# A change to a kernel

A Trainium2 kernel in Tile. Each change is traced through the code before it is run; then its result is given, and at the end why.

## The inputs

From the reference program:

~~~python
D_MODEL = 1024
BATCH = 1
SEQ = 1024
DEPTH = 1
D_MIX = D_MODEL
ATT_WIDTH = D_MIX // 2
SSD_WIDTH = D_MIX - ATT_WIDTH
HEAD_DIM = 64
N_Q_HEADS = ATT_WIDTH // HEAD_DIM
N_KV_HEADS = 2
Q_PER_KV = N_Q_HEADS // N_KV_HEADS
ROPE_AXIS_DIM = HEAD_DIM // 2
ROPE_THETA = 10000.0
Q_BLOCK = 128
GRID_W = 64
SSD_HEAD_DIM = 64
SSD_HEADS = SSD_WIDTH // SSD_HEAD_DIM
SSD_GROUPS = 2
HEADS_PER_GROUP = SSD_HEADS // SSD_GROUPS
D_STATE = 128
CONV_WIDTH = 5
CONV_CH = SSD_WIDTH + 2 * SSD_GROUPS * D_STATE
CHUNK = 128
N_DIRS = 2
D_FF = 2816
PLE_DIM = 256
N_NORMS = 4
ALPHA = (2.0 * DEPTH) ** 0.25
BETA = (8.0 * DEPTH) ** -0.25
SPLIT_SIZES = [N_Q_HEADS * HEAD_DIM, N_KV_HEADS * HEAD_DIM, N_KV_HEADS * HEAD_DIM,
               SSD_WIDTH, SSD_WIDTH, SSD_GROUPS * D_STATE, SSD_GROUPS * D_STATE,
               N_DIRS * SSD_HEADS]
IN_PROJ_WIDTH = sum(SPLIT_SIZES)
SPLIT_POINTS = [int(v) for v in np.cumsum(SPLIT_SIZES)[:-1]]
LN_EPS = 1e-5
RMS_EPS = 1e-6
~~~

## The kernel

This version passes the check below. Parts that the changes do not touch are left out, as marked.

~~~python
import math
from contextlib import ExitStack, contextmanager
import numpy as np
import concourse.bass as bass
import concourse.tile as tile
from concourse import mybir
F32 = mybir.dt.float32
F32R = mybir.dt.float32r
BF16 = mybir.dt.bfloat16
AF = mybir.ActivationFunctionType
ALU = mybir.AluOpType
AX = mybir.AxisListType
PSUM = bass.MemoryType.PSUM
DRAM = bass.MemoryType.DRAM
P = 128
S = 1024
D = 1024
NT = S // P
# ... lines 19 to 30 left out
class Layer:
    def __init__(self, ctx, tc, I, out):
        self.ctx, self.tc, self.nc, self.I, self.out = ctx, tc, tc.nc, I, out
        self.const = ctx.enter_context(tc.tile_pool(name="const", bufs=1))
# ... lines 35 to 38 left out
        self.ring = ctx.enter_context(tc.tile_pool(name="ring", bufs=10))
        self.xp = ctx.enter_context(tc.tile_pool(name="xp", bufs=1))
        nc = self.nc
        self.ident = self.const.tile([P, P], F32, name="ident")
# ... lines 43 to 58 left out
        before = {}
# ... lines 60 to 67 left out
    def behind(self, engine):
        return self.tc.issue_after(self.last(engine))
    def lo(self, out, full, hi, eng=None):
        (eng or self.nc.vector).tensor_tensor(out=out, in0=full, in1=hi.bitcast(F32), op=ALU.subtract)
    def open_raw(self, ctx, n):
        self.rp = ctx.enter_context(self.tc.tile_pool(name="rawp", bufs=n, side="right"))
# ... lines 74 to 77 left out
    def split(self, src, n=512, pool=None, eng=None):
        return self.split_into((pool or self.ring).tile([P, 2, 512], F32R, name="blk"), src, n, eng)
# ... lines 80 to 94 left out
        V = self.nc.vector
        t = self.small.tile([P, 16], F32, name="rs_t")[:, :n]
        V.tensor_tensor(out=t, in0=r, in1=r, op=ALU.mult)
        V.tensor_tensor(out=t, in0=t, in1=v, op=ALU.mult)
        V.tensor_scalar(out=t, in0=t, scalar1=-0.5, scalar2=1.5, op0=ALU.mult, op1=ALU.add)
        V.tensor_tensor(out=r, in0=r, in1=t, op=ALU.mult)
# ... lines 101 to 107 left out
    def tok(self, xT, t, ks=range(KD)):
        h, c = t // 4, slice((t % 4) * P, (t % 4 + 1) * P)
# ... lines 110 to 143 left out
    def ln_apply(self, a, k, gb, n=1):
        V = self.nc.vector
        mv, r, h, t, s = k[:, 0:2], *(k[:, i:i + 1] for i in range(3, 7))
        ms = [slice(i * (D // n), (i + 1) * (D // n)) for i in range(n)]
# ... lines 148 to 150 left out
        V.scalar_tensor_tensor(out=t, in0=r, scalar=h, in1=r, op0=ALU.mult, op1=ALU.mult)
        V.scalar_tensor_tensor(out=s, in0=t, scalar=1.5, in1=r, op0=ALU.add, op1=ALU.mult)
# ... lines 153 to 156 left out
    def to_xT(self, a, xT, t):
        nc = self.nc
        ps = self.psb().rearrange("p (k t) -> p k t", t=P)
        for k in range(KD):
            nc.tensor.transpose(out=ps[:, k], in_=a[:, k * P:(k + 1) * P], identity=self.ident)
        c = slice((t % 4) * P, (t % 4 + 1) * P)
# ... lines 163 to 174 left out
    def turn_blocks(self, X, *blocks):
        ps = self.psb().rearrange("p (u k t) -> p u k t", u=2, t=P)
        for u, (_, _, src) in enumerate(blocks):
            for k in range(4):
                self.nc.tensor.transpose(out=ps[:, u, k], in_=src[:, k * P:(k + 1) * P], identity=self.ident)
        for u, (name, t, _) in enumerate(blocks):
            self.put(X, name, slice(0, 4), slice((t % 4) * P, (t % 4 + 1) * P), ps[:, u])
# ... lines 182 to 196 left out
    def ffn_first(self, X, tmp, sg, g, between=None, mid=None, end=None):
# ... lines 198 to 210 left out
    def right_sums(self, c, i, wo):
        nc, V = self.nc, self.nc.vector
        pool = c.enter_context(self.tc.tile_pool(name=f"wsum{i}", bufs=1))
        to = [self.dram.tile([4, P, 512], F32, name=f"wT{i}_{q}") for q in range(NP)]
        lo, hi = slice(0, 512), slice(512, 1024)
# ... lines 216 to 233 left out
        def step(n):
# ... lines 235 to 237 left out
            with self.behind(mybir.EngineType.SP):
# ... lines 239 to 242 left out
    def left_factors(self, i, tmp):
        nc, V = self.nc, self.nc.vector
        hS = [self.dram.tile([7, P, 512], F32, name=f"hS{i}_{j}") for j in range(NP)]
        lo, hi = slice(0, 512), slice(512, 1024)
# ... lines 247 to 268 left out
    def ffn_rest(self, X, tmp, to, blocks, p1, sg, between=None, G=None):
        nc = self.nc
        V, G, A = nc.vector, G or nc.gpsimd, nc.scalar
        b2, b1, b3, b22, b4 = blocks
        u2, u3, p5 = (tmp.tile([P, 512], F32, name=name) for name in ("u2", "u3", "p5"))
        V.tensor_tensor(out=u2, in0=p1, in1=self.product(b2, X["T2"]), op=ALU.add)
# ... lines 275 to 277 left out
        V.tensor_tensor(out=u3, in0=u2, in1=self.product(b3, X["T3"]), op=ALU.add)
        G.tensor_tensor(out=u2, in0=u2, in1=p5, op=ALU.add)
        G.tensor_tensor(out=p5, in0=u3, in1=p5, op=ALU.add)
        V.tensor_tensor(out=u3, in0=u3, in1=self.product(b22, X["T4"]), op=ALU.add)
        V.tensor_tensor(out=sg[:, 512:], in0=u2, in1=self.product(b4, X["B22"]), op=ALU.add)
        A.activation(out=sg, in_=sg, func=AF.Silu)
        V.tensor_tensor(out=sg[:, :512], in0=sg[:, :512], in1=u3, op=ALU.mult)
        V.tensor_tensor(out=sg[:, 512:], in0=sg[:, 512:], in1=p5, op=ALU.mult)
        to(sg)
    def ffn_h(self, X, wi, tmp, store, pre=(), done=0, aside=None, mark=None):
# ... lines 288 to 308 left out
    def ring_raw(self, src):
        r = self.ring.tile([P, 1024], F32, name="blk")
        self.nc.sync.dma_start(out=r, in_=src)
        return r
    def ffn_strassen(self, c, hS, wo, wT, acc, load, hooks, last):
        nc = self.nc
        V, A = nc.vector, nc.scalar
        mp = c.enter_context(self.tc.tile_pool(name="macc", bufs=1))
        scale = 0.5 / ALPHA
        lo, hi = slice(0, 512), slice(512, 1024)
# ... lines 319 to 323 left out
        def fetch(n):
            (k, right, _), j = products[n // NP], n % NP
            raws[n] = self.ring.tile([P, 2, 512], F32, name="blk")
            nc.sync.dma_start(out=raws[n][:, 0], in_=hS[j][k])
            nc.sync.dma_start(out=raws[n][:, 1], in_=right(j))
# ... lines 329 to 351 left out
        def behind(to):
            with self.behind(mybir.EngineType.SP):
                load(*C[to])
# ... lines 355 to 357 left out
        for p, (_, _, to) in enumerate(products):
# ... lines 359 to 363 left out
            for j in range(NP):
# ... lines 365 to 370 left out
                if (p, j) in loads:
                    behind(loads[p, j])
# ... lines 373 to 375 left out
                for q in range(4):
                    cut = slice(q * P, (q + 1) * P)
# ... lines 378 to 384 left out
            with self.in_order(mybir.EngineType.DVE):
# ... lines 386 to 389 left out
    def ffn_y(self, c, i, x, hS, wo, wT, weights, after=None):
# ... lines 391 to 393 left out
        pools = [c.enter_context(tc.tile_pool(name=f"acc{i}{side}", bufs=1, side=side)) for side in ("right", "left")]
# ... lines 395 to 423 left out
        def tables():
            with self.behind(mybir.EngineType.SP):
                lnp.extend(self.load_ln(i, tp, ("s1", "s2")))
        hooks[1, 7] = [tables]
# ... lines 428 to 435 left out
        with ExitStack() as c2:
            self.ffn_strassen(c2, hS, wo, wT, acc, load, hooks, last)
        self.rp = c.enter_context(tc.tile_pool(name=f"rawy{i}", bufs=2))
        return acc, new, blocks, tp, turn
    def begin(self, pool, tmp, spare):
        nc, I = self.nc, self.I
        V, A = nc.vector, nc.scalar
        self.eD = self.dram.tile([NT, P, D], F32, name="eD")
        a = slice(0, 512)
# ... lines 445 to 448 left out
        def loaded(src):
            r, b = first.pop(0), self.ring.tile([P, 2, 512], F32R, name="blk")
# ... lines 451 to 453 left out
        def ple_unit(i, t, n):
            c = slice((t % 4) * P, (t % 4 + 1) * P)
# ... lines 456 to 459 left out
            with self.behind(mybir.EngineType.SP):
# ... lines 461 to 472 left out
        nc.sync.dma_start(out=self.ident, in_=I["ident"])
# ... lines 474 to 557 left out
    def in_proj(self, c, xT):
        nc, tc, I = self.nc, self.tc, self.I
        vpool = c.enter_context(tc.tile_pool(name="qkv", bufs=1))
        V = vpool.tile([P, NT, NKV, 2, HD], F32R, name="V")
# ... lines 562 to 566 left out
        with ExitStack() as c2:
            self.qkv_part(c2, xT)
        with ExitStack() as c2:
            self.xn_pool, wk = (c2.enter_context(tc.tile_pool(name=n, bufs=2)) for n in ("xturn", "xwork"))
            prep = self.ssd_prep(c2.enter_context(tc.tile_pool(name="prep", bufs=1)))
            self.xbc_part(c2, wk, xT, prep)
# ... lines 573 to 601 left out
    def qkv_part(self, c, xT):
        nc, tc, I = self.nc, self.tc, self.I
        Q, K, V = self.qkv
        tabs = c.enter_context(tc.tile_pool(name="tabs", bufs=1))
        wk = c.enter_context(tc.tile_pool(name="qwork", bufs=2))
        cs = tabs.tile([P, NT, HD], F32, name="cs")
        sn = tabs.tile([P, NT, HD], F32, name="sn")
        nc.sync.dma_start(out=cs, in_=I["cs"])
        nc.sync.dma_start(out=sn, in_=I["sn"])
        dtb = self.bcast(tabs, "dtb", "dt_bias", 16)
        T = {}
        def tables(nm, scale):
            w = self.bcast(tabs, f"w_{nm}", f"{nm}n", HD)
            ws = self.bcast(tabs, f"ws_{nm}", f"{nm}ns", HD)
            T1 = tabs.tile([P, NT, HD], F32, name="T1")
            T2 = tabs.tile([P, NT, HD], F32, name="T2")
# ... lines 618 to 630 left out
        def rope(v, nh, m, ss, r, nm, t):
# ... lines 632 to 636 left out
            for a in range(2):
                o = slice(a * H2, (a + 1) * H2)
                i = slice((1 - a) * H2, (2 - a) * H2)
# ... lines 640 to 652 left out
        def kv_back(t, st):
# ... lines 654 to 656 left out
            def turn():
                pt = self.pss().rearrange("p (g j t) -> p g j t", g=NKV, j=2)
                for g in range(NKV):
                    for j in range(2):
                        nc.tensor.transpose(out=pt[:, g, j], in_=kd[:, g, j].rearrange("p a d -> p (a d)").bitcast(F32), identity=self.ident)
# ... lines 662 to 666 left out
        def q_back(t, st):
# ... lines 668 to 670 left out
            def turn():
                pt = self.psb().rearrange("p (h t) -> p h t", t=P)
                qv = qs.bitcast(F32)
                for hh in range(NQ):
                    nc.tensor.transpose(out=pt[:, hh], in_=qv[:, hh].rearrange("p a d -> p (a d)"), identity=self.ident)
# ... lines 676 to 689 left out
        tables("q", HD ** -0.5)
# ... lines 691 to 695 left out
        for t in range(NT):
            ps = self.kv(t, xT)
            step(t, ps, kv_front, kv_back)
            if t == 0:
                tables("k", 1.0)
# ... lines 701 to 715 left out
    def xbc_part(self, c, wk, xT, prep):
        nc, tc, I = self.nc, self.tc, self.I
        tabs = c.enter_context(tc.tile_pool(name="xtab", bufs=1))
        cw = tabs.tile([P, 8, 6], F32, name="cw")
# ... lines 720 to 722 left out
        def conv(j, a, ps, c, n, o0, o1, first):
            if first:
                m = slice(max(c, o0), min(c + n, o1))
                nc.scalar.activation(out=a[:, m], in_=ps[:, m.start - c:m.stop - c], func=AF.Identity, bias=cw[:, j, 5:6], scale=cw[:, j, 2:3])
            for tap in (0, 1, 3, 4):
                d = tap - 2
                o = slice(max(o0, c - d), min(o1, c + n - d))
                if o.start < o.stop:
                    nc.vector.scalar_tensor_tensor(out=a[:, o], in0=ps[:, o.start + d - c:o.stop + d - c], scalar=cw[:, j, tap:tap + 1], in1=a[:, o], op0=ALU.mult, op1=ALU.add)
        for j in range(8):
# ... lines 733 to 753 left out
            if j < 6:
                xn = self.xn_pool.tile([P, NT, P], F32, name="xn_t")
                def turn(half, a=a, xn=xn, j=j):
                    pt = self.pss().rearrange("p (c t) -> p c t", t=P)
                    for q in range(4):
                        cc = half * 4 + q
                        nc.tensor.transpose(out=pt[:, q], in_=a[:, cc * P:(cc + 1) * P], identity=self.ident)
# ... lines 761 to 776 left out
    def ssd_prep(self, wk):
        nc, tc, I = self.nc, self.tc, self.I
        V = nc.vector
        N16 = NT * 16
        def tmp(nm, dt=F32):
# ... lines 782 to 784 left out
        V.tensor_scalar(out=m, in0=x, scalar1=-1.0, scalar2=None, op0=ALU.mult)
        V.tensor_tensor(out=u, in0=m, in1=x, op=ALU.max)
        nc.scalar.activation(out=u, in_=u, func=AF.Exp, scale=-1.0)
        V.tensor_scalar(out=den, in0=u, scalar1=2.0, scalar2=None, op0=ALU.add)
        V.reciprocal(den, den)
        V.tensor_tensor(out=z, in0=u, in1=den, op=ALU.mult)
        V.tensor_tensor(out=z2, in0=z, in1=z, op=ALU.mult)
        V.tensor_scalar(out=p, in0=z2, scalar1=1.0 / 19, scalar2=None, op0=ALU.mult)
        for d in (17, 15, 13, 11, 9, 7, 5, 3):
            V.scalar_tensor_tensor(out=p, in0=p, scalar=1.0 / d, in1=z2, op0=ALU.add, op1=ALU.mult)
        V.scalar_tensor_tensor(out=p, in0=p, scalar=1.0, in1=z, op0=ALU.add, op1=ALU.mult)
        V.tensor_scalar(out=m, in0=x, scalar1=0.0, scalar2=None, op0=ALU.max)
        V.scalar_tensor_tensor(out=x, in0=p, scalar=2.0, in1=m, op0=ALU.mult, op1=ALU.add)
# ... lines 798 to 821 left out
        for d in range(2):
            j = slice(d * 8, d * 8 + 8)
# ... lines 824 to 827 left out
        V.tensor_tensor(out=self.sdt, in0=self.sdt, in1=self.dt, op=ALU.mult)
# ... lines 829 to 831 left out
        for d in range(2):
            nc.tensor.matmul(pr[0:64, d * P:(d + 1) * P], lhsT=adt[:, d].rearrange("p c h -> p (c h)"), rhs=tri[:, d], start=True, stop=True)
            nc.tensor.transpose(out=pl[0:64, d * P:(d + 1) * P], in_=ldt[:, d].rearrange("p c h -> p (c h)"), identity=self.ident)
        FT = [wk.tile([64, 2, P], F32, name=f"FT{i}") for i in range(2)]
        nc.scalar.copy(out=FT[0], in_=pr[0:64, 0:256].rearrange("p (d l) -> p d l", d=2))
        V.tensor_tensor(out=FT[1], in0=FT[0], in1=pl[0:64, 0:256].rearrange("p (d l) -> p d l", d=2), op=ALU.subtract)
# ... lines 838 to 845 left out
    def attention(self, c, mixT, aside):
        nc, tc = self.nc, self.tc
        Q, K, V = self.qkv
# ... lines 849 to 858 left out
                    st[qh, hp] = dict(
                        raw=ev.tile([P, 512], F32, name="a_raw", bufs=2),
                        rsum=self.small.tile([P, 2, 4], F32, name="rsum"))
                st[qh, hp, hh] = [[p.tile([P, 4, 512], F32R, name=n) for n in names] for p, names in (
                    ((pt_pool, ("pth0", "pth1")), (pt_pool, ("ptl0", "ptl1"))),
                    ((self.xp, ("xh01", "xl01")), (self.xp, ("xh11", "xl11"))))[hh]]
            q0 = qh * 512 + qt * P
            ps = self.psb()
            for n in range(2):
                for j in range(2):
                    nc.tensor.matmul(ps[:, n * 512:(n + 1) * 512], lhsT=Q[:, h, q0:q0 + P], rhs=K[:, h // 4, j, n * 512:(n + 1) * 512], start=j == 0, stop=j == 1)
            return ps
        def softmax(i, ps):
            qh, hp, hh = units[i // 4]
            qt = i % 4
            nm = self.small.tile([P, 1], F32, name="nm")
            nc.vector.tensor_reduce(out=nm, in_=ps, axis=AX.X, op=ALU.max, negate=True)
            pr = pp.tile([P, S], F32, name="pr")
            nc.scalar.activation(out=pr, in_=ps, func=AF.Exp, bias=nm, scale=1.0, accum_out=st[qh, hp]["rsum"][:, hh, qt:qt + 1])
            st[i] = pr
        def turn(i):
            qh, hp, hh = units[i // 4]
            qt = i % 4
            pth, ptl = st[qh, hp, hh]
            pr = st.pop(i)
            los = []
            for half in range(2):
                pt = self.pss().rearrange("p (k t) -> p k t", t=P)
                for k in range(4):
                    kk = half * 4 + k
                    nc.tensor.transpose(out=pt[:, k], in_=pr[:, kk * P:(kk + 1) * P], identity=self.ident)
                hi, lo = (x[half][:, :, qt * P:(qt + 1) * P] for x in (pth, ptl))
                nc.scalar.copy(out=hi, in_=pt)
                los.append((lo, pt, hi))
            return los
        def values(u, part):
            qh, hp, hh = units[u]
            g = (hp * 2 + hh) // 4
            pth, ptl = st[qh, hp, hh]
            if part == 0:
                st["po"] = self.pss()
            po = st["po"]
            for k in (2 * part, 2 * part + 1):
                vw = V[:, k, g].rearrange("p a d -> p (a d)")
                nc.tensor.matmul(po, lhsT=vw, rhs=pth[k // 4][:, k % 4], start=k == 0, stop=False)
                nc.tensor.matmul(po, lhsT=vw, rhs=ptl[k // 4][:, k % 4], start=False, stop=k == KD - 1)
            if part < 3:
                return
            del st[qh, hp, hh]
            raw, rsum = st[qh, hp]["raw"], st[qh, hp]["rsum"]
            tmp = ev.tile([64, 512], F32, name="a_tmp")
            nc.scalar.copy(out=tmp, in_=po[64:128])
            nc.vector.tensor_tensor(out=raw[hh * 64:(hh + 1) * 64], in0=po[0:64], in1=tmp, op=ALU.add)
            if hh:
                rinv = self.small.tile([P, 2, 4], F32, name="rinv")
                nc.vector.reciprocal(rinv, rsum)
                rx = ev.tile([P, 4, 2, 64], F32, name="rx")
                nc.gpsimd.tensor_copy(rx, rinv.rearrange("p h q -> p q h").unsqueeze(3).broadcast_to([P, 4, 2, 64]))
                st["norm"] = (qh, hp, rx, raw)
        def normalise():
            if "norm" not in st:
                return
            qh, hp, rx, raw = st.pop("norm")
            R = self.pss()
            for qt in range(4):
                nc.tensor.matmul(R[:, qt * P:(qt + 1) * P], lhsT=rx[:, qt].rearrange("p h d -> p (h d)"), rhs=self.ident, start=True, stop=True)
            nc.vector.tensor_tensor(out=raw, in0=raw, in1=R, op=ALU.mult)
            hi, lo = (x[:, hp] for x in mixT[qh][0])
            nc.gpsimd.tensor_copy(hi, raw)
            nc.gpsimd.tensor_tensor(out=lo, in0=raw, in1=hi.bitcast(F32), op=ALU.subtract)
        n = 4 * len(units)
        for i in range(n + 8):
            ps = scores(i) if i < n else None
            los = turn(i - 2) if 2 <= i < n + 2 else []
            if 6 <= i < n + 6:
                values((i - 6) // 4, (i - 6) % 4)
            if (i - 6) % 4 == 1:
                normalise()
            if ps is not None:
                softmax(i, ps)
# ... lines 939 to 945 stand in the diff
        xb = ld.tile([P, 768], F32, name="xb")
        self.nc.sync.dma_start(out=xb, in_=self.xbn[ch])
        bc = ld.tile([P, 4, P], F32, name="bc")
        self.nc.sync.dma_start(out=bc, in_=self.bcT[:, :, ch * P:(ch + 1) * P])
        return xb, bc
    @staticmethod
    def heads(ap):
        return ap.rearrange("p (h d) -> p h d", d=HD)
    @staticmethod
    def per_head(small):
        return small.unsqueeze(2).broadcast_to([P, 8, HD])
    def scale_heads(self, out, src, small):
        for h in range(8):
            o = slice(h * HD, (h + 1) * HD)
            self.nc.scalar.activation(out=out[:, o], in_=src[:, o], func=AF.Identity, scale=small[:, h:h + 1])
    def offdiag(self, pool, state, d, ch, bc, y):
        nc = self.nc
        po = self.pss()
        for g in range(2):
            nc.tensor.matmul(po[:, g * 256:(g + 1) * 256], lhsT=bc[:, 2 + g], rhs=state[:, g * 256:(g + 1) * 256], start=True, stop=True)
        t_ = pool.tile([P, 512], F32, name="toff")
        nc.vector.tensor_tensor(out=self.heads(t_), in0=self.heads(po), in1=self.per_head(self.eF[:, ch, d * 8:d * 8 + 8]), op=ALU.mult)
        nc.vector.tensor_tensor(out=y, in0=y, in1=t_, op=ALU.add)
    def next_state(self, pool, state, d, ch, xb):
        nc = self.nc
        xs = pool.tile([P, 512], F32, name="xs")
        self.scale_heads(xs, xb, self.sdt[:, ch, d * 8:d * 8 + 8])
        pS = self.pss()
        for g in range(2):
            nc.tensor.matmul(pS[:, g * 256:(g + 1) * 256], lhsT=xb[:, 512 + g * P:512 + (g + 1) * P], rhs=xs[:, g * 256:(g + 1) * 256], start=True, stop=True)
        new = pool.tile([P, 512], F32, name="state")
        if state is None:
            nc.vector.tensor_copy(new, pS)
        else:
            self.scale_heads(new, state, self.cd[:, ch, d * 8:d * 8 + 8])
            nc.vector.tensor_tensor(out=new, in0=new, in1=pS, op=ALU.add)
        return new
# ... lines 983 to 997 stand in the diff
            for i in range(3):
# ... lines 999 to 1017 stand in the diff
        ep = c.enter_context(tc.tile_pool(name="sexp", bufs=2))
        two = c.enter_context(tc.tile_pool(name="stwo", bufs=2))
        self.accr = c.enter_context(tc.tile_pool(name="accr", bufs=2))
        LT, RT, mask, idb, dsk = self.LT, self.RT, self.mask, self.idb, self.dsk
        for ch in (NT - 1, NT - 2):
            loaded[ch] = self.chunk(ch)
        def front(ch):
            if ch > 1:
                loaded[ch - 2] = self.chunk(ch - 2)
            xb, bc = loaded[ch]
            rt = RT[ch % 2]
            if ch < NT - 2:
                self.rows(ch)
            E = []
            for d in range(2):
                pD = self.psb()
                for n in range(2):
                    o = pD[:, n * 512:(n + 1) * 512]
                    nc.tensor.matmul(o, lhsT=idb, rhs=mask[:, d].unsqueeze(1).broadcast_to([P, 4, P]), start=True, stop=False)
                    nc.tensor.matmul(o, lhsT=LT[d][:, ch], rhs=rt[:, n * 4:n * 4 + 4], start=False, stop=True)
                e = ep.tile([P, 8, P], F32, name=("Ef", "Eb")[d], bufs=2 + d)
                nc.scalar.activation(out=e.rearrange("p a b -> p (a b)"), in_=pD, func=AF.Exp)
                E.append(e)
            pcb = self.pss()
            for g in range(2):
                nc.tensor.matmul(pcb[:, g * P:(g + 1) * P], lhsT=bc[:, g], rhs=bc[:, 2 + g], start=True, stop=True)
            cb = two.tile([P, 2, P], F32, name="cb")
            nc.scalar.copy(out=cb, in_=pcb[:, :256].rearrange("p (g l) -> p g l", g=2))
            return xb, bc, E, cb
        def mid(ch, xb, bc, E, cb):
            y = two.tile([P, 512], F32, name="y", bufs=3)
            V.tensor_tensor(out=self.heads(y), in0=self.heads(xb[:, :512]), in1=self.per_head(dsk), op=ALU.mult)
            V.tensor_tensor(out=E[1], in0=E[1], in1=E[0], op=ALU.add)
            W = E[1]
            for g in range(2):
                V.tensor_tensor(out=W[:, 4 * g:4 * g + 4], in0=W[:, 4 * g:4 * g + 4], in1=cb[:, g].unsqueeze(1).broadcast_to([P, 4, P]), op=ALU.mult)
            return W, y
        def back(ch, xb, bc, W, y):
            py = self.pss()
            for h in range(8):
                nc.tensor.matmul(py[:, h * HD:(h + 1) * HD], lhsT=W[:, h], rhs=xb[:, h * HD:(h + 1) * HD], start=True, stop=True)
            V.tensor_tensor(out=y, in0=y, in1=py, op=ALU.add)
            nc.sync.dma_start(out=self.yd[ch], in_=y)
        st = None
        F, B = {}, {}
        for i in range(NT + 2):
            ch = NT - 1 - i
            if ch >= 0:
                F[ch] = front(ch)
            if 0 <= ch + 1 < NT:
                c1 = ch + 1
                xb, bc, E, cb = F.pop(c1)
                B[c1] = (c1, xb, bc) + mid(c1, xb, bc, E, cb)
                if c1 == 0:
                    fillers.pop(i)()
                if st is not None:
                    self.offdiag(two, st, 1, c1, bc, B[c1][4])
                if c1 > 0:
                    st = self.next_state(two, st, 1, c1, xb)
            if ch + 2 < NT:
                back(*B.pop(ch + 2))
            if i in fillers:
                fillers[i]()
    def ssd_left(self, c, loaded, late, mixT, fillers):
        nc, tc = self.nc, self.tc
        V = nc.vector
        two = c.enter_context(tc.tile_pool(name="lwork", bufs=2))
        snorm = late.tile([P, 512], F32, name="snorm", bufs=1)
        nc.sync.dma_start(out=snorm, in_=self.I["ssd_norm"].broadcast_to([P, 512]))
        rest = {}
        def load(ch):
            if ch > 3:
                loaded[ch] = self.chunk(ch)
            y = two.tile([P, 512], F32, name="y2", bufs=4)
            nc.sync.dma_start(out=y, in_=self.yd[ch])
            zs = late.tile([P, 512], F32, name="zs")
            nc.sync.dma_start(out=zs, in_=self.zd[ch])
            rest[ch] = zs, y
        def turn(ch, y):
            pt = self.pss().rearrange("p (k t) -> p k t", t=P)
            for k in range(4):
                nc.tensor.transpose(out=pt[:, k], in_=y[:, k * P:(k + 1) * P], identity=self.ident)
            hi, lo = (x[:, :, (ch % 4) * P:(ch % 4 + 1) * P] for x in mixT[ch // 4][1])
# ... lines 1101 to 1105 left out
        for ch in range(NT):
# ... lines 1107 to 1124 left out
            for g in range(2):
                o = slice(g * 256, (g + 1) * 256)
# ... lines 1127 to 1135 left out
    def out_proj(self, t, half, wm, mixT, a):
        nc = self.nc
        for n in range(2):
            m = slice(n * 512, (n + 1) * 512)
            ps = self.pss()
            self.mm3(ps, [(x, (w[n][:, 0], w[n][:, 1])) for x, w in zip(self.tok(mixT, t, range(half * 4, half * 4 + 4)), wm)])
            nc.vector.scalar_tensor_tensor(out=a[:, m], in0=ps, scalar=1.0 / ALPHA, in1=a[:, m], op0=ALU.mult, op1=ALU.add)
    def gate(self, c, xT, turn, acc, wg, lnp):
        nc, tc, I = self.nc, self.tc, self.I
# ... lines 1145 to 1150 left out
        for t in range(NT):
            e = wk.tile([P, D], F32, name="ge")
            nc.sync.dma_start(out=e, in_=self.eD[t])
            blocks = [(0, 512), (512, 512)] if t < NT - 1 else [(0, 512), (512, 256), (768, 256)]
            for b, (start, size) in enumerate(blocks):
                m, cut = slice(start, start + size), slice(start % 512, start % 512 + size)
                n = start // 512
                ps = self.pss()[:, :size]
                self.mm3(ps, [(x, (w[:, 0, cut], w[:, 1, cut])) for x, w in zip(self.tok(xT, t), wg[n * 8:n * 8 + 8])])
                if b == 1:
                    turn(t + 4)
                s = wk.tile([P, 512], F32, name="gs")[:, :size]
                nc.vector.tensor_tensor(out=s, in0=ps, in1=gb[:, m], op=ALU.add)
                nc.scalar.activation(out=s, in_=s, func=AF.Sigmoid)
                nc.vector.tensor_tensor(out=s, in0=s, in1=e[:, m], op=ALU.mult)
                nc.vector.scalar_tensor_tensor(out=acc[t][:, m], in0=s, scalar=1.0 / ALPHA, in1=acc[t][:, m], op0=ALU.mult, op1=ALU.add)
            stats = self.ln_stats(acc[t], blocks[-1][1])
            if waiting:
                waiting.pop()()
            def apply(t=t, stats=stats):
                o = self.out[t * P:(t + 1) * P, :]
                self.ln_apply(*stats, lnp, 2 if t == NT - 1 else 1)
                for m in (slice(0, 512), slice(512, 1024)):
                    nc.sync.dma_start(out=o[:, m], in_=acc[t][:, m])
            waiting.append(apply)
        waiting.pop()()
    def dump(self, name, ap):
        if name in self.I.get("_dbg", {}):
            self.nc.sync.dma_start(out=self.I["_dbg"][name], in_=ap)
    def ffn_work(self, c, i, n=2):
        tc = self.tc
        one = c.enter_context(tc.tile_pool(name=f"fw{i}", bufs=1))
        out = c.enter_context(tc.tile_pool(name=f"fo{i}", bufs=3))
        class Work:
            def more(self):
                self.rest = c.enter_context(tc.tile_pool(name=f"fx{i}", bufs=1))
            def all(self):
                self.left = c.enter_context(tc.tile_pool(name=f"fl{i}", bufs=1))
            def tile(self, shape, dt, name):
                if name == "sg":
                    return out.tile(shape, dt, name=name)
                if name in ("h1", "h2"):
                    return self.left.tile(shape, dt, name=name)
                if name in ("u2", "u3", "p5", "h3"):
                    return self.rest.tile(shape, dt, name=name)
                return one.tile(shape, dt, name=name, bufs=n if name == "p1" else 1)
        return Work()
    def run(self):
        nc, tc, I = self.nc, self.tc, self.I
        stop = I.get("_stop", 99)
        pad = self.ctx.enter_context(tc.tile_pool(name="pad", bufs=1, side="right"))
        nc.gpsimd.memset(pad.tile([P, 8], F32, name="pad"), 0.0)
        rctx = ExitStack()
        self.open_raw(rctx, 5)
        y0 = self.dram.tile([NT, P, D], F32, name="y0")
        with ExitStack() as c:
            pool = c.enter_context(tc.tile_pool(name="xE", bufs=1))
            tmp = self.ffn_work(c, 0, 3)
            tmp.more()
            tmp.all()
            hS, store = self.left_factors(0, tmp)
            wpool, wT, steps = self.right_sums(c, 0, I["wo1"])
            with self.in_order(mybir.EngineType.Activation, mybir.EngineType.DVE):
                X, pre, blocks0 = self.begin(pool, tmp, wpool)
            mark = self.last(mybir.EngineType.DVE)
            self.ffn_rest(X, tmp, lambda h: store(0, h), blocks0, *pre[0], G=nc.vector)
            self.ffn_h(X, I["wi1"], tmp, store, pre, 1, steps, mark)
        with ExitStack() as c:
            rctx.close()
            def after(t, a):
                nc.sync.dma_start(out=y0[t], in_=a)
                if stop == 1:
                    nc.sync.dma_start(out=self.out[t * P:(t + 1) * P, :], in_=a)
            _, xT, self.wz, _, turn = self.ffn_y(c, 0, lambda t: I["x"][t * P:(t + 1) * P, :], hS, I["wo1"], wT, [I["wz"][k] for k in range(4)], after)
            self.z_part(c, xT, turn, lambda t: self.q_weights() if t == 4 else None)
            self.pop(8)
        rctx.close()
        if stop == 1:
            return
        self.open_raw(rctx, 2)
        dctx = ExitStack()
        self.decays = dctx.enter_context(tc.tile_pool(name="decays", bufs=1))
        tables = dctx.enter_context(tc.tile_pool(name="srows", bufs=1))
# ... lines 1234 to 1247 stand in the diff
        self.yd = self.dram.tile([NT, P, 512], F32, name="yd")
        wm = [[], []]
        def weights(half):
            if half:
                blocks = []
                for i in range(2):
                    for k in (4, 6):
                        r = self.rp.tile([P, 1024], F32, name="raw")
                        halves = [r[:, j * 512:(j + 1) * 512] for j in range(2)]
                        for j, h in enumerate(halves):
                            nc.sync.dma_start(out=h, in_=I["wm"][k + j, :, i * 512:(i + 1) * 512])
                        blocks += [self.split(h) for h in halves]
            else:
                blocks = blocks0
            wm[half].extend(zip(blocks[:4], blocks[4:]))
        def attention_half(t, a):
            nc.sync.dma_start(out=a, in_=y0[t])
            self.out_proj(t, 0, wm[0], mixT, a)
        sctx = ExitStack()
        late = sctx.enter_context(tc.tile_pool(name="slate", bufs=2))
        self.ld = sctx.enter_context(tc.tile_pool(name="sload", bufs=4))
        loaded = {}
        with ExitStack() as c:
            def spilled(t):
                a = self.accr.tile([P, D], F32, name="accr")
                attention_half(t, a)
                nc.sync.dma_start(out=y1[t], in_=a)
            weights(0)
            for h in range(2):
                mixT[h].append(self.unit(h, 1))
            self.ssd_right(c, loaded, {i: lambda t=t: spilled(t) for t, i in enumerate((0, 1, 8))})
        rctx.close()
        actx, lctx = ExitStack(), ExitStack()
        ap = actx.enter_context(tc.tile_pool(name="acc1", bufs=8, side="right"))
        lp = lctx.enter_context(tc.tile_pool(name="lnp1", bufs=1, side="right"))
        self.open_raw(rctx, 2)
        lnp = self.load_ln(1, lp)
        acc = {}
        junk = []
        def resident(t):
            acc[t] = ap.tile([P, D], F32, name="acc1")
            attention_half(t, acc[t])
            if t == NT - 1:
                weights(1)
        def mixed(t):
            if t < 3:
                acc[t] = ap.tile([P, D], F32, name="acc1")
                nc.sync.dma_start(out=acc[t], in_=y1[t])
            a = acc[t]
            self.out_proj(t, 1, wm[1], mixT, a)
            if t < 3 or t == NT - 1:
                stats = self.ln_stats(a)
            else:
                stats = self.ln_stats_act(a, junk[t % 2] if junk else lp.tile([P, 512], F32, name="xt2"))
            def apply():
                self.ln_apply(*stats, lnp, 2 if t == NT - 1 else 1)
                nc.sync.dma_start(out=y2[t], in_=a)
            if t < NT - 1:
                apply()
            return apply
        with ExitStack() as c:
            fillers = [lambda t=t: resident(t) for t in range(3, NT)] + [lambda t=t: mixed(t) for t in range(3)]
            self.ssd_left(c, loaded, late, mixT, fillers + [lambda: mixed(3), lambda: mixed(4)])
        sctx.close()
        dctx.close()
        rctx.close()
        with ExitStack() as xc:
            pool = xc.enter_context(tc.tile_pool(name="xE", bufs=1))
            X = {n: [pool.tile([P, 4, 512], F32R, name=f"xE{n}{j}") for j in "hl"] for n in ("T1", "T2", "T3")}
            X["B11"], X["B21"], X["B22"] = self.unit(0, 0), self.unit(0, 1), self.unit(1, 0)
            V = nc.vector
            lo, hi = slice(0, 512), slice(512, 1024)
            tmp = self.ffn_work(xc, 1, 3)
            junk.extend(tmp.tile([P, 512], F32, name=n) for n in ("s3", "s4"))
            def w(i, j, to=None):
                r = self.ring.tile([P, 1024], F32, name="blk") if to is None else to
                nc.sync.dma_start(out=r, in_=I["wi2"][i, j])
                return r
            g0, u0 = w(0, 0), w(0, 1)
            sgs = [tmp.tile([P, S], F32, name="sg") for f in range(3)]
# ... lines 1328 to 1367 left out
            def last_ln():
                with self.behind(mybir.EngineType.Activation), self.behind(mybir.EngineType.DVE):
# ... lines 1370 to 1374 left out
            with self.in_order(mybir.EngineType.Activation, mybir.EngineType.DVE):
# ... lines 1376 to 1394 left out
        with ExitStack() as c:
# ... lines 1396 to 1399 left out
def layer_kernel(tc, I, out):
    with ExitStack() as ctx:
        layer = Layer(ctx, tc, I, out)
        with layer.in_order(mybir.EngineType.PE):
            layer.run()
def host_arrays(inputs):
# ... lines 1406 to 1449 left out
    A["ident"] = np.eye(P, dtype=np.float32)
# ... lines 1451 to 1453 left out
    A["mask"] = c(np.stack([(1 - le) * np.float32(NEG), (1 - le.T) * np.float32(NEG)], 1))
    rows = np.zeros((59, 8, P), np.float32)
    for part in range(3):
        for h in range(8):
            rows[3 + part * 8 + h, h] = -1.0
            rows[35 + part * 8 + h, h] = -1.0
    A["rows"] = rows
# ... lines 1461 to 1471 left out
    arrays, I = {}, {}
    for name, a in host_arrays(inputs).items():
        arrays[f"in_{name}_dram"] = a
        I[name] = nc.dram_tensor(f"in_{name}_dram", a.shape, mybir.dt.from_np(a.dtype), kind="ExternalInput").ap()
# ... lines 1476 to 1480 left out
~~~

## The check

Each version is built for the chip and then run in the instruction-level simulator with its race detector on. The run must end, and the outputs must be finite and agree with the reference within bounds. A version can fail by a data race, a semaphore race, a deadlock, NaN or inf, wrong values, a read of memory that it has not written, or a refusal by the build. The simulator fills memory that was never written with NaN and refuses most reads of bytes that still belong to an earlier tile. Tile gives a tile its slot at its first write; tiles of one tag take their slots in the order in which the code first writes them, while other ready work may be reordered; a deadlock over slots is found when the kernel is built.

## Change 1, to the kernel above

~~~diff
--- before.py
+++ after.py
@@ -939,7 +939,7 @@
             for a in los:
                 self.lo(*a)
             if i >= 8 and aside:
-                with self.behind(mybir.EngineType.Activation):
+                with self.behind(mybir.EngineType.Activation), self.behind(mybir.EngineType.DVE):
                     aside.pop(0)()
     def chunk(self, ch):
         ld = self.ld
@@ -983,15 +983,16 @@
     def rows(self, ch):
         for d in range(2):
             self.nc.sync.dma_start(out=self.RT[ch % 2][32 * d:32 * d + 3], in_=self.sc[0][d, :, ch])
-    def ssd_tables(self, pool, tmp):
+    def ssd_tables(self, pool):
         nc, I, V = self.nc, self.I, self.nc.vector
         G = nc.gpsimd
         self.LT = LT = [pool.tile([P, NT, P], BF16, name=f"LT{d}") for d in range(2)]
         self.RT = [pool.tile([P, 8, P], BF16, name=f"RT{b}") for b in range(2)]
         self.mask = pool.tile([P, 2, P], BF16, name="mask")
         self.idb = pool.tile([P, P], BF16, name="idb")
-        mraw = tmp.tile([P, 2, P], F32, name="mraw")
-        nc.sync.dma_start(out=mraw, in_=I["mask"])
+        rraw, mraw = (self.ring.tile([P, 8, P], F32, name="blk") for n in range(2))
+        nc.sync.dma_start(out=rraw[:59], in_=I["rows"])
+        nc.sync.dma_start(out=mraw[:, :2], in_=I["mask"])
         for d in range(2):
             G.memset(LT[d], 0.0)
             G.memset(LT[d][32 * d:32 * d + 3], 1.0)
@@ -999,19 +1000,16 @@
                 nc.sync.dma_start(out=LT[d][32 * d + 3 + 8 * i:32 * d + 11 + 8 * i], in_=self.sc[1][d, i].rearrange("c h l -> h c l"))
         for b in range(2):
             G.memset(self.RT[b], 0.0)
-        for n in range(2):
-            hs = slice(4 * n, 4 * n + 4)
-            rraw = tmp.tile([59, 4, P], F32, name="rraw")
-            nc.sync.dma_start(out=rraw, in_=I["rows"][:, hs])
-            for b in range(2):
-                V.tensor_copy(self.RT[b][:59, hs], rraw)
-        for b in range(2):
-            self.rows(NT - 1 - b)
-        V.tensor_copy(self.mask, mraw)
-        V.tensor_copy(self.idb, self.ident)
         dsk = pool.tile([P, 16], F32, name="dsk")
         nc.sync.dma_start(out=dsk[:, :8], in_=I["d_skip"].broadcast_to([P, 8]))
         self.dsk = dsk[:, :8]
+        def turned(b):
+            V.tensor_copy(self.RT[b][:59], rraw[:59])
+            self.rows(NT - 1 - b)
+        def masks():
+            V.tensor_copy(self.mask, mraw[:, :2])
+            V.tensor_copy(self.idb, self.ident)
+        return [lambda: turned(0), lambda: turned(1), masks]
     def ssd_right(self, c, loaded, fillers):
         nc, tc = self.nc, self.tc
         V = nc.vector
@@ -1234,14 +1232,14 @@
         with ExitStack() as c:
             self.in_proj(c, xT)
             rctx.close()
-            with ExitStack() as c2:
-                self.ssd_tables(tables, c2.enter_context(tc.tile_pool(name="stmp", bufs=1, side="right")))
+            with self.behind(mybir.EngineType.SP):
+                tabs = self.ssd_tables(tables)
             early = [self.ring_raw(I["wm"][k]) for k in range(4)]
             splits = [lambda i=i, r=r: blocks0.append(self.split(r[:, i * 512:(i + 1) * 512])) for i in range(2) for r in early]
             blocks0 = []
             mixT = [[self.unit(h, 0)] for h in range(2)]
             with ExitStack() as c2:
-                self.attention(c2, mixT, splits)
+                self.attention(c2, mixT, tabs + splits)
         self.open_raw(rctx, 2)
         y1 = self.dram.tile([NT, P, D], F32, name="y1")
         y2 = self.dram.tile([NT, P, D], F32, name="y2")
~~~

### Trace

Step 1. The hunks in order.
- Hunk at 939: the aside callbacks are issued behind the last Activation and the last DVE instruction, where before it was Activation alone.
- Hunk at 983: `ssd_tables` drops `tmp`. `rraw` and `mraw` become two ring tiles [P, 8, P] F32, tag `blk`, 4096 bytes per partition, loaded by DMA on SP.
- Hunk at 999: the half copies into RT, the two `rows` calls and the copies into `mask` and `idb` leave the straight line. They come back as three closures `turned(0)`, `turned(1)`, `masks`.
- Hunk at 1234: pool `stmp` goes, the table setup is traced behind SP, and attention gets `tabs + splits`.

Step 2. Hunk 939. Does a second `behind` close a cycle? `issue_after` adds edges only from instructions traced on the same engine to one already traced on it. DVE then waits for an earlier DVE instruction, and Activation for an earlier Activation one. Every edge points backwards in the trace, so these edges alone close no cycle.

Step 3. Ring tiles: shapes and first reads. A [P, 2, 512], a [P, 1024] and a [P, 8, 128] F32 tile are each 4096 bytes per partition, so the slot size is unchanged. `rraw[:59]` is written from `I["rows"]`, whose host shape is (59, 8, 128). The later read is also `rraw[:59]`, so partitions 59 to 127 are never read. `mraw[:, :2]` is [128, 2, 128]; the host stacks two [128, 128] arrays on axis 1, which agrees. The unwritten remainder of `mraw` is not read.

Step 4. Ring occupancy. Ten slots. `rraw` and `mraw` take 2 and `early` takes 4, so 6 are held and 4 are free once older holders go. Does the rest of the list fit?
- The table closures run first in the list; `turned(1)` is the last reader of `rraw`, `masks` of `mraw`. After them 6 slots are free.
- Splits for i=0 take 4, leaving 2. The split for i=1, r0 takes the fifth and ends `early[0]`; r1 takes the sixth and ends `early[1]`.
- The seventh and eighth use those two freed slots.

Eight live blocks remain out of ten. No slot wait runs against trace order in these lines. Earlier ring users are partly left out, but `in_proj` has been traced before this point.

Step 5. Are all closures run? With 16 units, n = 64, and the loop reaches i = 71. Pops begin at i = 8, so 64 chances exist for 3 + 8 = 11 entries. They run at i = 8 to 18: `turned(0)` at 8, `turned(1)` at 9, `masks` at 10. Whoever reads RT, `mask` and `idb` first is `front` in `ssd_right`, traced after attention. No read before write.

Step 6. The `masks` closure. Both are VectorE copies from F32 in SBUF to BF16 in SBUF, as before, with [P, 2, P] on each side of the first. `self.ident` is still resident in `const`. Legal and complete.

Step 7. The `turned` closures, with numbers. The removed code ran both copies for b = 0 and b = 1 over both halves and only then `self.rows(NT - 1 - b)`. The new body is:
`V.tensor_copy(self.RT[b][:59], rraw[:59])` then `self.rows(NT - 1 - b)`.
Which buffer does `rows` write? `self.RT[ch % 2][32 * d:32 * d + 3]`, with NT = 8.
- `turned(0)`: copy to RT[0][0:59]; `rows(7)` writes RT[7 % 2] = RT[1], partitions 0:3 and 32:35.
- `turned(1)`: copy to RT[1][0:59]; `rows(6)` writes RT[0], partitions 0:3 and 32:35.
So the index of the copy and the index of the DMA are crossed. RT[0] ends right: copy, then rows(6). RT[1] gets its rows(7) first and then the full copy over partitions 0:59, which covers 0:3 and 32:35.

Step 8. Could the scheduler put the copy before the DMA? Tile tracks write-after-write on the tile, so the copy traced later waits for the DMA traced earlier. The overwrite is therefore ordered: not a race, and certain on every schedule.

Step 9. Does the copied data equal the lost data? The host `rows` array is zeros except `rows[3 + part * 8 + h, h]` and `rows[35 + part * 8 + h, h]`. Partitions 0 to 2 and 32 to 34 are zero. RT[1] therefore holds zeros where the three parts of chunk 7's row term belong.

Step 10. Is it repaired before use? `front` has `if ch < NT - 2: self.rows(ch)`, that is ch < 6. Chunk 7 is the first trip, takes `rt = RT[ch % 2]` = RT[1] and does not reload. Chunk 6 uses the intact RT[0]; chunk 5 reloads RT[1]. So exactly chunk 7 is wrong.

Step 11. Effect. The matmul with `lhsT=LT[d][:, ch]` has 1.0 in partitions 32d to 32d+2 against these zero rows, so the exponent loses its output-position term and keeps only the source term and the mask. `E` for both directions of chunk 7 is off by a factor that depends on position and head. It enters W, then `py`, then `yd[7]`, which `ssd_left` loads, so the last 128 tokens come out wrong. Without the row term the exponent is minus the source term, which is positive where decays have accumulated. Past about 88 the fp32 Exp would overflow to inf. The sizes of `dt` and the decay rates are in left-out lines, so this is possible but not shown.

Step 12. Remaining places. LT's fills are unchanged in order: memset, ones, then DMAs. The RT memset on GpSimd precedes the copies through a tracked dependency. `tables` still comes from `srows`, and removing `stmp` frees space.

Step 13. Weighing. Races, slots and unwritten reads close. The crossed index is met on every schedule: chunk 7 runs with a zero row term. The forecast is finite but wrong outputs, with inf from Exp the rival if the accumulated decays are large.

Verdict before the run: it gives wrong values (chance of passing: 3 in 100).

### Result

The version produced NaN or inf.

~~~text
NonfiniteError: dt.float32@big_9631_set:[[1024, 128], [1, 1024]]_acted has 1081 nonfinite elements, 0.824737548828125%
~~~

## Trying a fix

Step 7 found the crossed index; step 11 foresaw inf. The message's [[1024, 128], [1, 1024]] holds 131072 elements, 1081 of them 0.8247%; it matches `e`, likely the Exp output for chunk 7. The copy must fill the buffer that its `rows` call writes next; `1 - b` keeps chunk 7 first.

~~~diff
--- before.py
+++ after.py
@@ -1005,5 +1005,5 @@
         self.dsk = dsk[:, :8]
         def turned(b):
-            V.tensor_copy(self.RT[b][:59], rraw[:59])
+            V.tensor_copy(self.RT[1 - b][:59], rraw[:59])
             self.rows(NT - 1 - b)
         def masks():
~~~

`turned(0)` now copies to RT[1] before `rows(7)` writes it, and `turned(1)` copies to RT[0] before `rows(6)`. Both buffers keep their row terms, so the unbalanced positive exponent goes. Slots, shapes and instruction counts are unchanged, and the build already accepted them. The remaining risk is a fault after the point where the first run stopped, or a nonfinite tile that was not `e`; both look small. Chance of passing: 94 in 100.

The patched version passed the check.

The pass bears out the crossed index: one changed subscript removed the nonfinite values. It does not show which tile held them; `pr` in `softmax` has the shape of `e` too, and the sizes behind "likely the Exp output for chunk 7" are in left-out lines. The patch cures the fault, adds no ordering beyond the intended copy-then-load on each buffer and keeps the whole change; the patched version was not run on a chip.

## Why change 1 failed

The rule comes from the code: `rows(ch)` writes `self.RT[ch % 2]`, so the full copy into that buffer must come first. Before the change every copy stood ahead of both `self.rows` calls, which hid any mismatch of index. A chip would be harmed too (not run): the overwrite is ordered, so chunk 7's values are lost there as well.

The trace in hindsight. Steps 7 to 10 reached the real cause. The wrong turn is in step 13, "The forecast is finite but wrong outputs, with inf from Exp the rival". Step 11 had already set down the sign, "positive where decays have accumulated", and the overflow limit near 88. Step 13 then treated finite results as the default without support.

The printed code left overflow open and gave no bound against it. The surviving term is likely a sum over up to 128 positions (`adt` against `tri`; `FT[1]` also subtracts the turned `ldt`), so an average of about 0.7 per position would bring it near the limit, and `Exp` has no clamp in `front`. One element past the limit is enough. The decay sizes are in lines left out, so certainty was not available.

Step 5's "With 16 units" is inferred, since `units` is not printed; the pops at i = 8 to 10 do not depend on it.

To carry over. When straight-line set-up becomes per-buffer closures, write out the buffer index of every copy and load in each closure, and check that the load follows the copy into the same buffer. Where a lost term feeds an unclamped Exp, take the sign and length of what remains before choosing between wrong values and inf.
